# A change to a kernel

A Trainium2 kernel in Tile. Each change is traced through the code before it is run; then its result is given, and at the end why.

## The inputs

From the reference program:

~~~python
D_MODEL = 2048
BATCH = 1
SEQ = 256
DEPTH = 1
N_MIXERS = 3
N_MEM = 256
NORM_EPS = 1e-6
SSD_EXPAND = 2
SSD_INNER = SSD_EXPAND * D_MODEL
SSD_HEADDIM = 64
SSD_HEADS = SSD_INNER // SSD_HEADDIM
SSD_STATE = 128
SSD_GROUPS = 8
SSD_CONV = 4
SSD_CHUNK = 128
SSD_CONV_DIM = SSD_INNER + 2 * SSD_GROUPS * SSD_STATE
SSD_IN_DIM = SSD_INNER + SSD_CONV_DIM + 2 * SSD_HEADS
DT_MIN = 1e-3
DT_MAX = 1e-1
MLSTM_HEADS = 8
MLSTM_QK_DIM = D_MODEL // 2
MLSTM_V_DIM = D_MODEL
MLSTM_QK_HEAD = MLSTM_QK_DIM // MLSTM_HEADS
MLSTM_V_HEAD = MLSTM_V_DIM // MLSTM_HEADS
MLSTM_CHUNK = 128
MLSTM_IN_DIM = 2 * MLSTM_QK_DIM + 2 * MLSTM_V_DIM + 4 * MLSTM_HEADS
RG_WIDTH = D_MODEL
RG_BLOCKS = 8
RG_BLOCK_DIM = RG_WIDTH // RG_BLOCKS
RG_CONV = 4
RG_C = 8.0
RG_A_MIN = 0.9
RG_A_MAX = 0.999
XA_HEADS = 4
XA_HEAD_DIM = D_MODEL // XA_HEADS
FFN_DIM = 5632
FFN_CONV = 3
kernel_name = "bidir_hybrid_ssd_mlstm_rglru_trunk"
~~~

The reference program's inputs, by name, type and shape:

~~~text
x: float32 [1, 256, 2048]
mem: float32 [1, 256, 2048]
mem_norm: float32 [2048]
mix_norm: float32 [1, 2048]
xattn_norm: float32 [1, 2048]
xattn_wq: float32 [1, 2048, 2048]
xattn_wkv: float32 [1, 2048, 4096]
xattn_wo: float32 [1, 2048, 2048]
ffn_norm: float32 [1, 2048]
ffn_w_up: float32 [1, 2048, 11264]
ffn_conv_w: float32 [1, 3, 5632]
ffn_conv_b: float32 [1, 5632]
ffn_w_down: float32 [1, 5632, 2048]
ssd_w_in: float32 [1, 2048, 10368]
ssd_conv_w: float32 [1, 4, 6144]
ssd_conv_b: float32 [1, 6144]
ssd_dt_bias: float32 [1, 2, 64]
ssd_a_log: float32 [1, 2, 64]
ssd_d_skip: float32 [1, 64]
ssd_norm: float32 [1, 4096]
ssd_w_out: float32 [1, 4096, 2048]
mlstm_w_in: float32 [0, 2048, 6176]
mlstm_gate_bias: float32 [0, 4, 8]
mlstm_head_norm: float32 [0, 2048]
mlstm_w_out: float32 [0, 2048, 2048]
rglru_w_in: float32 [0, 2048, 4096]
rglru_conv_w: float32 [0, 4, 2048]
rglru_conv_b: float32 [0, 2048]
rglru_gate_w: float32 [0, 2, 8, 256, 512]
rglru_gate_b: float32 [0, 2, 8, 512]
rglru_lambda: float32 [0, 2, 2048]
rglru_w_out: float32 [0, 2048, 2048]
final_norm: float32 [2048]
~~~

## The kernel

This version passes the check below.

~~~python
from contextlib import ExitStack
import concourse.bass as bass
import concourse.tile as tile
from concourse import mybir
from concourse.masks import make_identity
from concourse._compat import with_exitstack
F32 = mybir.dt.float32
F32R = mybir.dt.float32r
AF = mybir.ActivationFunctionType
ALU = mybir.AluOpType
AX = mybir.AxisListType
P = 128
T = 256
D = 2048
INNER = 4096
GROUPS = 8
FFN = 5632
EPS = 1e-6
HEAD_SCALE = 512.0 ** -0.5
PARAM_WIDTHS = [
    ("g_mix", 16), ("g_xa", 16), ("g_ffn", 16), ("g_mem", 16), ("g_ssd", 32), ("dskip", 32),
    ("conv_w", 192), ("conv_b", 48), ("fconv_w", 132), ("fconv_b", 44), ("dt_bias", 1), ("a_log", 1),
]
PARAM_AT = {}
_at = 0
for _n, _w in PARAM_WIDTHS:
    PARAM_AT[_n] = _at
    _at += _w
NPARAM = _at
@with_exitstack
def kernel_body(
    ctx: ExitStack,
    tc: tile.TileContext,
    x: bass.AP,
    mem: bass.AP,
    params: bass.AP,
    final_norm: bass.AP,
    w_in: bass.AP,
    w_out: bass.AP,
    wq: bass.AP,
    wkv: bass.AP,
    wo: bass.AP,
    w_up: bass.AP,
    w_down: bass.AP,
    out: bass.AP,
):
    nc = tc.nc
    const = ctx.enter_context(tc.tile_pool(name="const", bufs=1))
    dram = ctx.enter_context(tc.tile_pool(name="dram", bufs=1, space=bass.MemoryType.DRAM))
    ring_raw = ctx.enter_context(tc.tile_pool(name="ring_raw", bufs=5))
    ring = ctx.enter_context(tc.tile_pool(name="ring", bufs=4))
    unit_pool = ctx.enter_context(tc.tile_pool(name="unit_pool", bufs=11))
    ps_g = ctx.enter_context(tc.tile_pool(name="ps_g", bufs=2, space=bass.MemoryType.PSUM))
    ps_m = ctx.enter_context(tc.tile_pool(name="ps_m", bufs=4, space=bass.MemoryType.PSUM))
    def sb(pool, shape, tag, dtype=F32, **kw):
        return pool.tile(shape, dtype, tag=tag, name=tag, **kw)
    def psum_g():
        return sb(ps_g, [P, 2, 512], "psg")
    def psum_m():
        return sb(ps_m, [P, 512], "psm")
    par = sb(const, [P, NPARAM], "par")
    nc.gpsimd.dma_start(out=par, in_=params)
    def pcol(name, i=0):
        c = PARAM_AT[name] + i
        return par[:, c:c + 1]
    ident = sb(const, [P, P], "ident")
    make_identity(nc, ident)
    ones = sb(const, [P, P], "ones")
    nc.gpsimd.memset(ones, 1.0)
    tri = sb(const, [P, 2, P], "tri")
    nc.gpsimd.memset(tri, 1.0)
    nc.gpsimd.affine_select(out=tri[:, 0, :], in_=tri[:, 0, :], compare_op=ALU.is_ge, fill=0.0,
                            base=0, pattern=[[1, P]], channel_multiplier=-1)
    nc.gpsimd.affine_select(out=tri[:, 1, :], in_=tri[:, 1, :], compare_op=ALU.is_ge, fill=0.0,
                            base=0, pattern=[[-1, P]], channel_multiplier=1)
    def new_unit():
        both = sb(unit_pool, [P, 4, 2, T], "unit", F32R)
        return both[:, :, 0, :], both[:, :, 1, :], both
    def split_scaled(unit, j, src, gcol):
        hi, lo, _ = unit
        nc.scalar.activation(out=hi[:, j, :], in_=src, func=AF.Identity, scale=gcol)
        nc.vector.scalar_tensor_tensor(out=lo[:, j, :], in0=src, scalar=gcol,
                                       in1=hi[:, j, :].bitcast(F32), op0=ALU.mult, op1=ALU.subtract)
    def split_plain(hi, lo, src):
        nc.scalar.copy(out=hi, in_=src)
        nc.vector.tensor_tensor(out=lo, in0=src, in1=hi.bitcast(F32), op=ALU.subtract)
    def load_raw(wv, k0, cols):
        width = sum(n for _, n in cols)
        kc = 1024 // width
        raw = sb(ring_raw, [P, kc, width], "raw")
        at = 0
        for c0, n in cols:
            nc.sync.dma_start(out=raw[:, :, at:at + n], in_=wv[:, k0:k0 + kc, c0:c0 + n])
            at += n
        return raw
    def load_weights(wv, k0, cols, raw=None):
        width = sum(n for _, n in cols)
        kc = 1024 // width
        if raw is None:
            raw = load_raw(wv, k0, cols)
        hi = sb(ring, [P, kc, width], "w_hi", F32R)
        lo = sb(ring, [P, kc, width], "w_lo", F32R)
        split_plain(hi, lo, raw)
        return hi, lo
    def kview(w):
        return w.rearrange("(kt p) n -> p kt n", p=P)
    def gemm_feat(units, wv, cols, k_first=0, first_raw=None):
        width = sum(n for _, n in cols)
        nft = width // P
        kc = 1024 // width
        nk = 4 * len(units)
        ps = psum_g()
        banks = [ps[:, b, :] for b in range((nft + 1) // 2)]
        for k0 in range(0, nk, kc):
            hi, lo = load_weights(wv, k_first + k0, cols, first_raw if k0 == 0 else None)
            for kk in range(kc):
                kt = k0 + kk
                uh = units[kt // 4][0][:, kt % 4, :]
                ul = units[kt // 4][1][:, kt % 4, :]
                for ft in range(nft):
                    dst = banks[ft // 2][:, (ft % 2) * T:(ft % 2 + 1) * T]
                    wh = hi[:, kk, ft * P:(ft + 1) * P]
                    wl = lo[:, kk, ft * P:(ft + 1) * P]
                    first = kt == 0 and ft % 2 == 0
                    last = kt == nk - 1 and (ft % 2 == 1 or ft == nft - 1)
                    nc.tensor.matmul(dst, wh, uh, start=first, stop=False, skip_group_check=True)
                    nc.tensor.matmul(dst, wh, ul, start=False, stop=False, skip_group_check=True)
                    nc.tensor.matmul(dst, wl, uh, start=False, stop=last, skip_group_check=True)
        return banks
    def gemm_feat_wide(units, wv, cols):
        nk = 4 * len(units)
        ps = psum_g()
        for k0 in range(0, nk, 4):
            hi, lo = load_weights(wv, k0, cols)
            for kk in range(4):
                kt = k0 + kk
                unit = units[kt // 4]
                for ft in range(2):
                    fs = slice(ft * P, (ft + 1) * P)
                    nc.tensor.matmul(ps[:, ft, :], hi[:, kk, fs], unit[2][:, kt % 4].rearrange("p s t -> p (s t)"),
                                     start=(kt == 0), stop=False, skip_group_check=True)
                    nc.tensor.matmul(ps[:, ft, :T], lo[:, kk, fs], unit[0][:, kt % 4, :], start=False,
                                     stop=(kt == nk - 1), skip_group_check=True)
        return ps
    def add_halves(dst, ps):
        nc.scalar.copy(out=dst, in_=ps[:, :, T:])
        nc.vector.tensor_tensor(out=dst, in0=ps[:, :, :T], in1=dst, op=ALU.add)
    def gemm_tok(units, wv, c0, k_first=0):
        nk = 4 * len(units)
        banks = [psum_m() for _ in range(2)]
        for k0 in range(0, nk, 2):
            hi, lo = load_weights(wv, k_first + k0, [(c0, 512)])
            order = [(0, 0), (0, 1), (1, 0), (1, 1)]
            if k0 == nk - 2:
                order = [(0, 0), (1, 0), (0, 1), (1, 1)]
            for kk, tt in order:
                kt = k0 + kk
                uh = units[kt // 4][0][:, kt % 4, tt * P:(tt + 1) * P]
                ul = units[kt // 4][1][:, kt % 4, tt * P:(tt + 1) * P]
                nc.tensor.matmul(banks[tt], uh, hi[:, kk, :], start=(kt == 0), stop=False)
                nc.tensor.matmul(banks[tt], uh, lo[:, kk, :], start=False, stop=False)
                nc.tensor.matmul(banks[tt], ul, hi[:, kk, :], start=False, stop=(kt == nk - 1))
        return banks
    def two(bank):
        return bank.rearrange("p (j t) -> p j t", t=T)
    def rows2(r):
        return r.unsqueeze(1).broadcast_to([P, 2, T])
    def add_square(pool, acc, src2, first):
        if first:
            nc.scalar.activation(out=acc, in_=src2, func=AF.Square)
        else:
            sq = sb(pool, [P, 2, T], "sq")
            nc.scalar.activation(out=sq, in_=src2, func=AF.Square)
            nc.vector.tensor_tensor(out=acc, in0=acc, in1=sq, op=ALU.add)
    def rsqrt_mean(pool, dst, total, n, tags=("rs_v", "rs_s")):
        shape = [dst.shape[0], dst.shape[1]]
        v = sb(pool, shape, tags[0])
        s = sb(pool, shape, tags[1])
        nc.vector.tensor_scalar(out=v, in0=total, scalar1=1.0 / n, scalar2=EPS, op0=ALU.mult, op1=ALU.add)
        nc.scalar.activation(out=s, in_=v, func=AF.Sqrt)
        nc.vector.reciprocal(out=dst, in_=s)
        nc.vector.tensor_tensor(out=v, in0=v, in1=dst, op=ALU.mult)
        nc.vector.tensor_tensor(out=v, in0=v, in1=s, op=ALU.add)
        nc.vector.tensor_scalar(out=v, in0=v, scalar1=0.5, scalar2=None, op0=ALU.mult)
        nc.vector.reciprocal(out=dst, in_=v)
    def inv_rms(pool, acc, dst, n, tags=("rs_v", "rs_s")):
        ps = psum_m()
        nc.tensor.matmul(ps[:, :T], ones, acc[:, 0, :], start=True, stop=False)
        nc.tensor.matmul(ps[:, :T], ones, acc[:, 1, :], start=False, stop=True)
        rsqrt_mean(pool, dst, ps[:, :T], n, tags)
    r_mix = sb(const, [P, T], "r_mix")
    r_ssd = sb(const, [P, T], "r_ssd")
    xT_d = sb(dram, [P, 16, T], "xT_d")
    cum_d = sb(dram, [2, P, P], "cum_d")
    ecum_d = sb(dram, [P, P], "ecum_d")
    w_in_v = kview(w_in)
    units_mix = [new_unit() for _ in range(4)]
    with tc.tile_pool(name="xin", bufs=1) as xin:
        xt = [sb(xin, [P, D], f"x{tt}") for tt in range(2)]
        dt_w = []
        for q4 in range(4):
            if q4 == 2:
                dt_w.append(load_raw(w_in_v, 0, [(10240, P)]))
            for tt in range(2):
                nc.sync.dma_start(out=xt[tt][:, q4 * 512:(q4 + 1) * 512],
                                    in_=x[tt * P:(tt + 1) * P, q4 * 512:(q4 + 1) * 512])
        ss = sb(xin, [P, 2, 4], "x_ss")
        for u in range(4):
            stage = sb(xin, [P, 4, T], "x_stage", bufs=2)
            for jj in range(2):
                ps = psum_m()
                for j in range(2):
                    kt = u * 4 + jj * 2 + j
                    for tt in range(2):
                        nc.tensor.transpose(out=ps[:, j * T + tt * P:j * T + (tt + 1) * P],
                                            in_=xt[tt][:, kt * P:(kt + 1) * P], identity=ident)
                for j in range(2):
                    split_scaled(units_mix[u], jj * 2 + j, two(ps)[:, j, :], pcol("g_mix", u * 4 + jj * 2 + j))
                nc.vector.tensor_copy(out=stage[:, jj * 2:jj * 2 + 2, :], in_=two(ps))
            nc.sync.dma_start(out=xT_d[:, u * 4:(u + 1) * 4, :], in_=stage)
        dt_bank = gemm_feat(units_mix, w_in_v, [(10240, P)], first_raw=dt_w[0])[0]
        for q4 in range(4):
            for tt in range(2):
                junk = sb(xin, [P, 512], "x_junk")
                nc.scalar.activation(out=junk, in_=xt[tt][:, q4 * 512:(q4 + 1) * 512], func=AF.Square,
                                     accum_out=ss[:, tt, q4:q4 + 1])
        tot = sb(xin, [P, 2], "x_tot")
        r_x = sb(xin, [P, 2], "r_x")
        nc.vector.tensor_reduce(out=tot, in_=ss, axis=AX.X, op=ALU.add)
        rsqrt_mean(xin, r_x, tot, D)
        ps = psum_m()
        for tt in range(2):
            rb = sb(xin, [P, P], "r_b", bufs=2)
            nc.vector.tensor_scalar(out=rb, in0=ones, scalar1=r_x[:, tt:tt + 1], scalar2=None, op0=ALU.mult)
            nc.tensor.matmul(ps[:, tt * P:(tt + 1) * P], rb, ident, start=(tt == 0), stop=(tt == 1), skip_group_check=True)
        nc.vector.tensor_copy(out=r_mix, in_=ps[:, :T])
    dt_tok = sb(const, [P, 2, P], "dt_tok")
    ldt_tok = sb(const, [P, 2, P], "ldt_tok")
    off_tok = sb(const, [P, 2, P], "off_tok")
    dx_tok = sb(const, [P, 2, 64], "dx_tok")
    units_y = []
    with tc.tile_pool(name="ssd", bufs=1) as ssd:
        acc_y = sb(ssd, [P, 2, T], "acc_y")
        room = [sb(ssd, [P, 8, T], "r"), sb(ssd, [P, 4, T], "t2", bufs=2)]
        pieces = [room[0][:, i, :] for i in range(8)] + [room[1][:, i, :] for i in range(4)]
        xr = pieces[0]
        nc.vector.tensor_tensor(out=xr, in0=dt_bank[:, :T], in1=r_mix, op=ALU.mult)
        nc.vector.tensor_scalar(out=xr, in0=xr, scalar1=pcol("dt_bias"), scalar2=None, op0=ALU.add)
        ex = pieces[1]
        nc.scalar.activation(out=ex, in_=xr, func=AF.Abs)
        nc.scalar.activation(out=ex, in_=ex, func=AF.Exp, scale=-1.0)
        w1 = pieces[2]
        nc.vector.tensor_scalar(out=w1, in0=ex, scalar1=1.0, scalar2=None, op0=ALU.add)
        lw = pieces[3]
        nc.scalar.activation(out=lw, in_=w1, func=AF.Ln)
        nc.vector.tensor_scalar(out=w1, in0=w1, scalar1=-1.0, scalar2=None, op0=ALU.add)
        eq = pieces[4]
        nc.vector.tensor_scalar(out=eq, in0=w1, scalar1=0.0, scalar2=None, op0=ALU.is_equal)
        nc.vector.tensor_tensor(out=w1, in0=w1, in1=eq, op=ALU.add)
        nc.vector.reciprocal(out=w1, in_=w1)
        nc.vector.tensor_tensor(out=lw, in0=lw, in1=w1, op=ALU.mult)
        nc.vector.tensor_tensor(out=lw, in0=lw, in1=eq, op=ALU.add)
        nc.vector.tensor_tensor(out=lw, in0=lw, in1=ex, op=ALU.mult)
        dtT = pieces[5]
        nc.vector.scalar_tensor_tensor(out=dtT, in0=xr, scalar=0.0, in1=lw, op0=ALU.max, op1=ALU.add)
        a_neg = sb(const, [P, 1], "a_neg")
        nc.scalar.activation(out=a_neg, in_=pcol("a_log"), func=AF.Exp)
        nc.vector.tensor_scalar(out=a_neg, in0=a_neg, scalar1=-1.0, scalar2=None, op0=ALU.mult)
        laT = pieces[6]
        nc.vector.tensor_scalar(out=laT, in0=dtT, scalar1=a_neg, scalar2=None, op0=ALU.mult)
        la_tok = pieces[7].rearrange("p (c l) -> p c l", l=P)
        for src, dst in ((dtT, dt_tok), (laT, la_tok)):
            ps = psum_m()
            for c in range(2):
                nc.tensor.transpose(out=ps[:, c * P:(c + 1) * P], in_=src[:, c * P:(c + 1) * P], identity=ident)
            nc.vector.tensor_copy(out=dst.rearrange("p c h -> p (c h)"), in_=ps[:, :T])
        cumT = pieces[8].rearrange("p (c l) -> p c l", l=P)
        for c in range(2):
            ps = psum_m()
            nc.tensor.matmul(ps[:, :T], la_tok[:, c, :], tri.rearrange("p d l -> p (d l)"), start=True, stop=True)
            nc.vector.tensor_copy(out=cumT[0:64, c, :], in_=ps[0:64, 0:P])
            nc.vector.tensor_copy(out=cumT[64:128, c, :], in_=ps[64:128, P:2 * P])
            nc.sync.dma_start(out=cum_d[c], in_=cumT[:, c, :])
        dec = pieces[9][:, :P]
        for c, end in ((0, P - 1), (1, 0)):
            rows = slice(c * 64, (c + 1) * 64)
            nc.vector.tensor_scalar(out=dec[rows], in0=cumT[rows, c, :], scalar1=cumT[rows, c, end:end + 1],
                                    scalar2=None, op0=ALU.subtract)
            nc.scalar.activation(out=dec[rows], in_=dec[rows], func=AF.Exp, scale=-1.0)
            nc.vector.tensor_tensor(out=dec[rows], in0=dec[rows], in1=dtT[rows, c * P:(c + 1) * P], op=ALU.mult)
        ps = psum_m()
        for c in range(2):
            nc.tensor.transpose(out=ps[:, c * P:(c + 1) * P], in_=cumT[:, c, :], identity=ident)
        nc.vector.tensor_scalar(out=ldt_tok, in0=dt_tok, scalar1=1e-37, scalar2=None, op0=ALU.max)
        nc.scalar.activation(out=ldt_tok, in_=ldt_tok, func=AF.Ln)
        nc.vector.tensor_tensor(out=off_tok.rearrange("p c h -> p (c h)"), in0=ldt_tok.rearrange("p c h -> p (c h)"),
                                in1=ps[:, :T], op=ALU.subtract)
        ecum = pieces[10][:, :P]
        for c in range(2):
            rows = slice((1 - c) * 64, (2 - c) * 64)
            nc.scalar.activation(out=ecum[rows], in_=cumT[rows, c, :], func=AF.Exp)
        nc.sync.dma_start(out=ecum_d, in_=ecum)
        ps = psum_m()
        nc.tensor.transpose(out=ps[:, :P], in_=dec, identity=ident)
        nc.vector.tensor_copy(out=dx_tok.rearrange("p c h -> p (c h)"), in_=ps[:, :P])
        def conv_silu(banks, f0s, dst):
            for b, bank in enumerate(banks):
                s = sb(ssd, [P, 2, T], "cv_s", bufs=2)
                nc.vector.tensor_tensor(out=s, in0=two(bank), in1=rows2(r_mix), op=ALU.mult)
                a = dst[:, 2 * b:2 * b + 2, :]
                for j in range(2):
                    f = f0s[2 * b + j]
                    w = lambda t: pcol("conv_w", f * 4 + t)
                    nc.scalar.activation(out=a[:, j, :], in_=s[:, j, :], func=AF.Identity, scale=w(2), bias=pcol("conv_b", f))
                    for tap, off in ((0, 2), (1, 1)):
                        nc.vector.scalar_tensor_tensor(out=a[:, j, off:], in0=s[:, j, :T - off], scalar=w(tap),
                                                       in1=a[:, j, off:], op0=ALU.mult, op1=ALU.add)
                    nc.vector.scalar_tensor_tensor(out=a[:, j, :T - 1], in0=s[:, j, 1:], scalar=w(3),
                                                   in1=a[:, j, :T - 1], op0=ALU.mult, op1=ALU.add)
                nc.scalar.activation(out=a, in_=a, func=AF.Silu)
        def project(g):
            xs = sb(ssd, [P, 4, T], "xs", bufs=2)
            conv_silu(gemm_feat(units_mix, w_in_v, [(INNER + g * 512, 512)]), [g * 4 + j for j in range(4)], xs)
            bc = sb(ssd, [P, 2, T], "bc", bufs=2)
            conv_silu(gemm_feat(units_mix, w_in_v, [(2 * INNER + g * P, P), (2 * INNER + 1024 + g * P, P)]),
                      [32 + g, 40 + g], bc)
            return xs, bc
        def project_z(g):
            sz = sb(ssd, [P, 4, T], "sz")
            for b, bank in enumerate(gemm_feat(units_mix, w_in_v, [(g * 512, 512)])):
                nc.vector.tensor_tensor(out=sz[:, 2 * b:2 * b + 2, :], in0=two(bank), in1=rows2(r_mix), op=ALU.mult)
                nc.scalar.activation(out=sz[:, 2 * b:2 * b + 2, :], in_=sz[:, 2 * b:2 * b + 2, :], func=AF.Silu)
            return sz
        ecum_v = ecum_d.rearrange("(d g j q) l -> g q d j l", d=2, g=GROUPS, q=2)
        cum_v = cum_d.rearrange("c (d g h) l -> c g d h l", d=2, g=GROUPS)
        def scan_group(g, xs, bc, sz):
            hs = slice(g * 8, (g + 1) * 8)
            er = sb(ssd, [P, 2, 4, P], "er")
            for q in range(2):
                for d in range(2):
                    nc.sync.dma_start(out=er[q * 64:(q + 1) * 64, d], in_=ecum_v[g, q, d].partition_broadcast(64))
            xs_tok = sb(ssd, [P, 2, 512], "xs_tok")
            xsd = sb(ssd, [P, 2, 512], "xsd")
            for c in range(2):
                ps = psum_m()
                for j in range(4):
                    nc.tensor.transpose(out=ps[:, j * P:(j + 1) * P], in_=xs[:, j, c * P:(c + 1) * P], identity=ident)
                nc.scalar.copy(out=xs_tok[:, c, :], in_=ps)
                nc.vector.tensor_tensor(out=xsd[:, c, :].rearrange("p (h f) -> p h f", f=64),
                                        in0=ps.rearrange("p (h f) -> p h f", f=64),
                                        in1=dx_tok[:, c, hs].unsqueeze(2).broadcast_to([P, 8, 64]), op=ALU.mult)
            b_tok = sb(ssd, [P, 2, P], "b_tok")
            ps = psum_m()
            for c in range(2):
                nc.tensor.transpose(out=ps[:, c * P:(c + 1) * P], in_=bc[:, 0, c * P:(c + 1) * P], identity=ident)
            nc.scalar.copy(out=b_tok.rearrange("p c n -> p (c n)"), in_=ps[:, :T])
            st = sb(ssd, [P, 2, 512], "st")
            for c in range(2):
                ps = psum_m()
                nc.tensor.matmul(ps, b_tok[:, c, :], xsd[:, c, :], start=True, stop=True)
                nc.scalar.copy(out=st[:, c, :], in_=ps)
            for c in range(2):
                cl = slice(c * P, (c + 1) * P)
                r = sb(ssd, [P, 2, 8, P], "r")
                nc.sync.dma_start(out=r, in_=cum_v[c, g].partition_broadcast(P))
                ps_cb = psum_m()
                nc.tensor.matmul(ps_cb[:, :P], bc[:, 0, cl], bc[:, 1, cl], start=True, stop=True)
                cb = sb(ssd, [P, 2, P], "cb")
                nc.vector.tensor_tensor(out=cb, in0=ps_cb[:, :P].unsqueeze(1).broadcast_to([P, 2, P]), in1=tri, op=ALU.mult)
                for h in range(8):
                    for d in range(2):
                        hd = d * 64 + g * 8 + h
                        nc.vector.tensor_scalar(out=r[:, d, h, :], in0=r[:, d, h, :], scalar1=off_tok[:, c, hd:hd + 1],
                                                scalar2=ldt_tok[:, c, hd:hd + 1], op0=ALU.add, op1=ALU.min)
                t2 = sb(ssd, [P, 8, P], "t2", bufs=2)
                for d in range(2):
                    nc.scalar.activation(out=r[:, d], in_=r[:, d], func=AF.Exp)
                for d in range(2):
                    nc.vector.tensor_tensor(out=r[:, d], in0=r[:, d],
                                            in1=cb[:, d:d + 1, :].broadcast_to([P, 8, P]), op=ALU.mult)
                nc.vector.tensor_tensor(out=t2, in0=r[:, 0], in1=r[:, 1], op=ALU.add)
                ps_o = psum_m()
                for j in range(4):
                    nc.tensor.matmul(ps_o[:, j * P:(j + 1) * P], st[:, 1 - c, j * P:(j + 1) * P], bc[:, 1, cl],
                                     start=(j == 0), stop=(j == 3), skip_group_check=True)
                ps_y = psum_m()
                for h in range(8):
                    dst = ps_y[(h % 2) * 64:(h % 2 + 1) * 64, (h // 2) * P:(h // 2 + 1) * P]
                    nc.tensor.matmul(dst, xs_tok[:, c, h * 64:(h + 1) * 64], t2[:, h, :],
                                     start=(h < 2), stop=(h >= 6), skip_group_check=True)
                for j in range(4):
                    nc.vector.scalar_tensor_tensor(out=xs[:, j, cl], in0=xs[:, j, cl], scalar=pcol("dskip", g * 4 + j),
                                                   in1=ps_y[:, j * P:(j + 1) * P], op0=ALU.mult, op1=ALU.add)
                yo = er[:, 1 - c]
                nc.vector.tensor_tensor(out=yo, in0=ps_o.rearrange("p (j l) -> p j l", l=P), in1=yo, op=ALU.mult)
                nc.vector.tensor_tensor(out=xs[:, :, cl], in0=xs[:, :, cl], in1=yo, op=ALU.add)
            unit = new_unit()
            for b in range(2):
                bs = slice(2 * b, 2 * b + 2)
                nc.vector.tensor_tensor(out=xs[:, bs, :], in0=xs[:, bs, :], in1=sz[:, bs, :], op=ALU.mult)
                add_square(ssd, acc_y, xs[:, bs, :], g == 0 and b == 0)
                for j in range(2 * b, 2 * b + 2):
                    split_scaled(unit, j, xs[:, j, :], pcol("g_ssd", g * 4 + j))
            units_y.append(unit)
        nxt = project(0)
        for g in range(GROUPS):
            cur = nxt
            if g + 1 < GROUPS:
                nxt = project(g + 1)
            sz = project_z(g)
            scan_group(g, *cur, sz)
        inv_rms(ssd, acc_y, r_ssd, INNER, ("cb", "b_tok"))
    def residual_units(pool, hT, units, wv, u, gname, acc_t, r=None, wide=True):
        unit = new_unit()
        banks = None if wide else gemm_feat(units, wv, [(u * 512, 512)])
        for b in range(2):
            hv = hT[:, u * 4 + 2 * b:u * 4 + 2 * b + 2, :]
            if wide:
                ps = gemm_feat_wide(units, wv, [(u * 512 + b * 256, 256)])
                if r is None:
                    nc.vector.tensor_tensor(out=hv, in0=ps[:, :, T:], in1=hv, op=ALU.add)
                    nc.vector.tensor_tensor(out=hv, in0=ps[:, :, :T], in1=hv, op=ALU.add)
                else:
                    t = sb(pool, [P, 2, T], "res_t", bufs=2)
                    add_halves(t, ps)
                    nc.vector.tensor_tensor(out=t, in0=t, in1=rows2(r), op=ALU.mult)
            else:
                t = sb(pool, [P, 2, T], "res_t", bufs=2)
                nc.vector.tensor_tensor(out=t, in0=two(banks[b]), in1=rows2(r), op=ALU.mult)
            if r is not None:
                nc.vector.tensor_tensor(out=hv, in0=t, in1=hv, op=ALU.add)
            add_square(pool, acc_t, hv, u == 0 and b == 0)
            for j in range(2 * b, 2 * b + 2):
                split_scaled(unit, j, hT[:, u * 4 + j, :], pcol(gname, u * 4 + j))
        return unit
    units_mem = [new_unit() for _ in range(4)]
    with tc.tile_pool(name="memp", bufs=1) as memp:
        mt = []
        for tt in range(2):
            m = sb(memp, [P, D], f"mem{tt}")
            nc.sync.dma_start(out=m, in_=mem[tt * P:(tt + 1) * P, :])
            ss = sb(memp, [P, 4], f"mss{tt}")
            for q4 in range(4):
                junk = sb(memp, [P, 512], "junk")
                nc.scalar.activation(out=junk, in_=m[:, q4 * 512:(q4 + 1) * 512], func=AF.Square,
                                     accum_out=ss[:, q4:q4 + 1])
            rs = sb(memp, [P, 1], f"mrs{tt}")
            tot = sb(memp, [P, 1], f"mtot{tt}")
            nc.vector.tensor_reduce(out=tot, in_=ss, axis=AX.X, op=ALU.add)
            rsqrt_mean(memp, rs, tot, D)
            nc.vector.tensor_scalar(out=m, in0=m, scalar1=rs, scalar2=None, op0=ALU.mult)
            mt.append(m)
        for u in range(4):
            for jj in range(2):
                ps = psum_m()
                for j in range(2):
                    kt = u * 4 + jj * 2 + j
                    for tt in range(2):
                        nc.tensor.transpose(out=ps[:, j * T + tt * P:j * T + (tt + 1) * P],
                                            in_=mt[tt][:, kt * P:(kt + 1) * P], identity=ident)
                for j in range(2):
                    split_scaled(units_mem[u], jj * 2 + j, two(ps)[:, j, :], pcol("g_mem", u * 4 + jj * 2 + j))
    with tc.tile_pool(name="res", bufs=1) as res:
        hT = sb(res, [P, 16, T], "hT")
        r_xa = sb(res, [P, T], "r_xa")
        r_ffn = sb(res, [P, T], "r_ffn")
        nc.sync.dma_start(out=hT, in_=xT_d)
        with tc.tile_pool(name="att", bufs=1) as att:
            w_out_v = kview(w_out)
            units_xa = []
            acc_h = sb(att, [P, 2, T], "acc_h")
            for u in range(4):
                units_xa.append(residual_units(att, hT, units_y, w_out_v, u, "g_xa", acc_h, r_ssd, wide=u >= 2))
            inv_rms(att, acc_h, r_xa, D)
            wkv_v = kview(wkv)
            wq_v = kview(wq)
            units_o = []
            r_col = sb(att, [P, 2], "r_col")
            ps = psum_m()
            for tt in range(2):
                nc.tensor.transpose(out=ps[:, tt * P:(tt + 1) * P], in_=r_xa[:, tt * P:(tt + 1) * P], identity=ident)
            nc.vector.tensor_scalar(out=r_col.unsqueeze(2), in0=ps[:, :T].rearrange("p (c l) -> p c l", l=P)[:, :, 0:1],
                                    scalar1=HEAD_SCALE, scalar2=None, op0=ALU.mult)
            def pair(tag, shape):
                return (sb(att, shape, tag + "_hi", F32R), sb(att, shape, tag + "_lo", F32R))
            def split_banks(dst, banks):
                for b, bank in enumerate(banks):
                    split_plain(dst[0][:, 2 * b:2 * b + 2, :], dst[1][:, 2 * b:2 * b + 2, :], two(bank))
                return dst
            def split_wide(dst, units, wv, c0):
                for b in range(2):
                    t = sb(att, [P, 2, T], "res_t", bufs=2)
                    add_halves(t, gemm_feat_wide(units, wv, [(c0 + b * 256, 256)]))
                    split_plain(dst[0][:, 2 * b:2 * b + 2, :], dst[1][:, 2 * b:2 * b + 2, :], t)
                return dst
            def query(hd):
                return split_wide(pair("q", [P, 4, T]), units_xa, wq_v, hd * 512)
            def key(hd):
                return split_wide(pair("k", [P, 4, T]), units_mem, wkv_v, hd * 512)
            def value(hd):
                v = pair("v", [P, 2, 512])
                for tt, bank in enumerate(gemm_tok(units_mem, wkv_v, D + hd * 512)):
                    split_plain(v[0][:, tt, :], v[1][:, tt, :], bank)
                return v
            def three(out_ap, lhsT, rhs, first, last):
                nc.tensor.matmul(out_ap, lhsT[0], rhs[0], start=first, stop=False, skip_group_check=True)
                nc.tensor.matmul(out_ap, lhsT[0], rhs[1], start=False, stop=False, skip_group_check=True)
                nc.tensor.matmul(out_ap, lhsT[1], rhs[0], start=False, stop=last, skip_group_check=True)
            def weights_of(hd, q, k):
                ps = psum_m()
                for tt in range(2):
                    for j in range(4):
                        three(two(ps)[:, tt, :], [a[:, j, tt * P:(tt + 1) * P] for a in q], [a[:, j, :] for a in k],
                              tt == 0 and j == 0, tt == 1 and j == 3)
                mx = sb(att, [P, 2], "mx")
                nc.vector.tensor_reduce(out=mx, in_=two(ps), axis=AX.X, op=ALU.max)
                nc.vector.scalar_tensor_tensor(out=mx, in0=mx, scalar=-1.0, in1=r_col, op0=ALU.mult, op1=ALU.mult)
                p_t = sb(att, [P, 2, T], "p_t")
                sm = sb(att, [P, 2], "sm")
                for tt in range(2):
                    nc.scalar.activation(out=p_t[:, tt, :], in_=two(ps)[:, tt, :], func=AF.Exp, scale=r_col[:, tt:tt + 1],
                                         bias=mx[:, tt:tt + 1], accum_out=sm[:, tt:tt + 1])
                nc.vector.reciprocal(out=sm, in_=sm)
                for tt in range(2):
                    nc.vector.tensor_scalar(out=p_t[:, tt, :], in0=p_t[:, tt, :], scalar1=sm[:, tt:tt + 1],
                                            scalar2=None, op0=ALU.mult)
                return p_t
            def attend(hd, p_t, v):
                ps = psum_m()
                for mm in range(2):
                    for tt in range(2):
                        nc.tensor.transpose(out=ps[:, mm * T + tt * P:mm * T + (tt + 1) * P],
                                            in_=p_t[:, tt, mm * P:(mm + 1) * P], identity=ident)
                pT = pair("pT", [P, 2, T])
                split_plain(pT[0], pT[1], two(ps))
                banks = []
                for b in range(2):
                    ps = psum_m()
                    for j in range(2):
                        c0 = (2 * b + j) * P
                        for mm in range(2):
                            three(two(ps)[:, j, :], [a[:, mm, c0:c0 + P] for a in v], [a[:, mm, :] for a in pT],
                                  j == 0 and mm == 0, j == 1 and mm == 1)
                    banks.append(ps)
                units_o.append(split_banks(new_unit(), banks))
            q, k, v = query(0), key(0), value(0)
            for hd in range(4):
                p_t = weights_of(hd, q, k)
                if hd < 3:
                    q = query(hd + 1)
                attend(hd, p_t, v)
                if hd < 3:
                    k, v = key(hd + 1), value(hd + 1)
            wo_v = kview(wo)
            units_ffn = []
            acc_f = sb(att, [P, 2, T], "acc_h")
            for u in range(4):
                units_ffn.append(residual_units(att, hT, units_o, wo_v, u, "g_ffn", acc_f))
            inv_rms(att, acc_f, r_ffn, D)
        with tc.tile_pool(name="ffn", bufs=1) as ffn:
            h_tok = sb(ffn, [P, 2, D], "h_tok")
            fn_bc = sb(ffn, [P, D], "fn_bc")
            nc.sync.dma_start(out=fn_bc, in_=final_norm.partition_broadcast(P))
            w_up_v = kview(w_up)
            w_down_v = kview(w_down)
            def ffn_unit(i):
                sg = sb(ffn, [P, 4, T], "sg")
                for b in range(2):
                    s = sb(ffn, [P, 2, T], "f_s", bufs=2)
                    add_halves(s, gemm_feat_wide(units_ffn, w_up_v, [(i * 512 + b * 256, 256)]))
                    nc.vector.tensor_tensor(out=s, in0=s, in1=rows2(r_ffn), op=ALU.mult)
                    a = sb(ffn, [P, 2, T], "f_a")
                    for j in range(2):
                        f = i * 4 + 2 * b + j
                        w = lambda t: pcol("fconv_w", f * 3 + t)
                        nc.scalar.activation(out=a[:, j, :], in_=s[:, j, :], func=AF.Identity, scale=w(1),
                                             bias=pcol("fconv_b", f))
                        nc.vector.scalar_tensor_tensor(out=a[:, j, 1:], in0=s[:, j, :T - 1], scalar=w(0),
                                                       in1=a[:, j, 1:], op0=ALU.mult, op1=ALU.add)
                        nc.vector.scalar_tensor_tensor(out=a[:, j, :T - 1], in0=s[:, j, 1:], scalar=w(2),
                                                       in1=a[:, j, :T - 1], op0=ALU.mult, op1=ALU.add)
                    nc.scalar.activation(out=sg[:, 2 * b:2 * b + 2, :], in_=a, func=AF.Silu)
                unit = new_unit()
                for b in range(2):
                    bs = slice(2 * b, 2 * b + 2)
                    s = sb(ffn, [P, 2, T], "f_s", bufs=2)
                    add_halves(s, gemm_feat_wide(units_ffn, w_up_v, [(FFN + i * 512 + b * 256, 256)]))
                    nc.vector.tensor_tensor(out=s, in0=s, in1=rows2(r_ffn), op=ALU.mult)
                    nc.vector.tensor_tensor(out=s, in0=s, in1=sg[:, bs, :], op=ALU.mult)
                    split_plain(unit[0][:, bs, :], unit[1][:, bs, :], s)
                return unit
            def to_tokens():
                for tt in range(2):
                    for q4 in range(4):
                        ps = psum_m()
                        for j in range(4):
                            nc.tensor.transpose(out=ps[:, j * P:(j + 1) * P],
                                                in_=hT[:, q4 * 4 + j, tt * P:(tt + 1) * P], identity=ident)
                        nc.scalar.copy(out=h_tok[:, tt, q4 * 512:(q4 + 1) * 512], in_=ps)
            units_h = []
            for i in range(6):
                units_h.append(ffn_unit(i))
                if i == 0:
                    to_tokens()
            for n in range(4):
                for tt, bank in enumerate(gemm_tok(units_h, w_down_v, n * 512)):
                    hv = h_tok[:, tt, n * 512:(n + 1) * 512]
                    nc.vector.tensor_tensor(out=hv, in0=bank, in1=hv, op=ALU.add)
            units_h = [ffn_unit(i) for i in range(6, 11)]
            fss = sb(ffn, [P, 2, 4], "fss")
            warm = sb(ffn, [P, 1], "warm")
            nc.vector.tensor_tensor(out=warm, in0=units_h[-1][1][:, 3, 0:1].bitcast(F32),
                                    in1=units_h[-1][1][:, 3, 0:1].bitcast(F32), op=ALU.mult)
            nc.scalar.activation(out=warm, in_=warm, func=AF.Sqrt)
            for n in range(4):
                ns = slice(n * 512, (n + 1) * 512)
                for tt, bank in enumerate(gemm_tok(units_h, w_down_v, n * 512, k_first=24)):
                    hv = h_tok[:, tt, ns]
                    nc.vector.tensor_tensor(out=hv, in0=bank, in1=hv, op=ALU.add)
                    junk = sb(ffn, [P, 512], "f_junk")
                    nc.scalar.activation(out=junk, in_=hv, func=AF.Square, accum_out=fss[:, tt, n:n + 1])
                    if n < 3:
                        nc.vector.tensor_tensor(out=hv, in0=hv, in1=fn_bc[:, ns], op=ALU.mult)
            for tt in range(2):
                frs = sb(ffn, [P, 1], f"frs{tt}")
                ftot = sb(ffn, [P, 1], f"ftot{tt}")
                nc.vector.tensor_reduce(out=ftot, in_=fss[:, tt, :], axis=AX.X, op=ALU.add)
                rsqrt_mean(ffn, frs, ftot, D, (f"rs_v{tt}", f"rs_s{tt}"))
                for n in range(4):
                    ns = slice(n * 512, (n + 1) * 512)
                    hv = h_tok[:, tt, ns]
                    if n == 3:
                        nc.vector.scalar_tensor_tensor(out=hv, in0=hv, scalar=frs, in1=fn_bc[:, ns],
                                                       op0=ALU.mult, op1=ALU.mult)
                    elif n == 1:
                        nc.scalar.activation(out=hv, in_=hv, func=AF.Copy, scale=frs)
                    else:
                        nc.vector.tensor_scalar(out=hv, in0=hv, scalar1=frs, scalar2=None, op0=ALU.mult)
                    nc.sync.dma_start(out=out[tt * P:(tt + 1) * P, ns], in_=hv)
def kernel(**inputs):
    import numpy as _np
    import concourse.bacc as _bacc
    import concourse.tile as _tile
    from concourse import mybir as _mybir
    from concourse.bass_utils import run_bass_kernel_spmd as _run
    def cols(a):
        return _np.asarray(a).reshape(-1, P).T
    def taps(a):
        a = _np.asarray(a)
        return a.reshape(a.shape[0], -1, P).transpose(2, 1, 0).reshape(P, -1)
    dskip = _np.broadcast_to(_np.asarray(inputs["ssd_d_skip"][0]).reshape(64, 1), (64, 64))
    params = _np.ascontiguousarray(_np.concatenate([
        cols(inputs["mix_norm"][0]), cols(inputs["xattn_norm"][0]), cols(inputs["ffn_norm"][0]),
        cols(inputs["mem_norm"]), cols(inputs["ssd_norm"][0]), cols(dskip),
        taps(inputs["ssd_conv_w"][0]), cols(inputs["ssd_conv_b"][0]),
        taps(inputs["ffn_conv_w"][0]), cols(inputs["ffn_conv_b"][0]),
        cols(inputs["ssd_dt_bias"][0]), cols(inputs["ssd_a_log"][0])], axis=1))
    feeds = [
        ("x", inputs["x"][0]), ("mem", inputs["mem"][0]), ("params", params),
        ("final_norm", inputs["final_norm"]), ("w_in", inputs["ssd_w_in"][0]), ("w_out", inputs["ssd_w_out"][0]),
        ("wq", inputs["xattn_wq"][0]), ("wkv", inputs["xattn_wkv"][0]), ("wo", inputs["xattn_wo"][0]),
        ("w_up", inputs["ffn_w_up"][0]), ("w_down", inputs["ffn_w_down"][0]),
    ]
    nc = _bacc.Bacc("TRN2", target_bir_lowering=False, num_devices=1)
    arrays, args = {}, []
    for name, a in feeds:
        a = _np.ascontiguousarray(a)
        arrays[f"in_{name}_dram"] = a
        args.append(nc.dram_tensor(f"in_{name}_dram", a.shape, _mybir.dt.from_np(a.dtype), kind="ExternalInput").ap())
    args.append(nc.dram_tensor("out_0_dram", (T, D), _mybir.dt.float32, kind="ExternalOutput").ap())
    with _tile.TileContext(nc, schedule_with_timeline_sim=True) as tc:
        kernel_body(tc, *args)
    r = _run(nc, [arrays], core_ids=[0])
    return r.results[0]["out_0_dram"].reshape(1, T, D)
~~~

## The check

Each version is built for the chip and then run in the instruction-level simulator with its race detector on. The run must end, and the outputs must be finite and agree with the reference within bounds. A version can fail by a data race, a semaphore race, a deadlock, NaN or inf, wrong values, a read of memory that it has not written, or a refusal by the build. The simulator fills memory that was never written with NaN and refuses most reads of bytes that still belong to an earlier tile. Tile gives a tile its slot at its first write; tiles of one tag take their slots in the order in which the code first writes them, while other ready work may be reordered; a deadlock over slots is found when the kernel is built.

## Change 1, to the kernel above

~~~diff
--- before.py
+++ after.py
@@ -1,4 +1,4 @@
-from contextlib import ExitStack
+from contextlib import ExitStack, nullcontext
 import concourse.bass as bass
 import concourse.tile as tile
 from concourse import mybir
@@ -93,14 +93,18 @@
             nc.sync.dma_start(out=raw[:, :, at:at + n], in_=wv[:, k0:k0 + kc, c0:c0 + n])
             at += n
         return raw
+    ahead = [0]
+    def urgent():
+        return tc.high_priority(offset=ahead[0]) if ahead[0] else nullcontext()
     def load_weights(wv, k0, cols, raw=None):
         width = sum(n for _, n in cols)
         kc = 1024 // width
-        if raw is None:
-            raw = load_raw(wv, k0, cols)
-        hi = sb(ring, [P, kc, width], "w_hi", F32R)
-        lo = sb(ring, [P, kc, width], "w_lo", F32R)
-        split_plain(hi, lo, raw)
+        with urgent():
+            if raw is None:
+                raw = load_raw(wv, k0, cols)
+            hi = sb(ring, [P, kc, width], "w_hi", F32R)
+            lo = sb(ring, [P, kc, width], "w_lo", F32R)
+            split_plain(hi, lo, raw)
         return hi, lo
     def kview(w):
         return w.rearrange("(kt p) n -> p kt n", p=P)
@@ -143,8 +147,9 @@
                                      stop=(kt == nk - 1), skip_group_check=True)
         return ps
     def add_halves(dst, ps):
-        nc.scalar.copy(out=dst, in_=ps[:, :, T:])
-        nc.vector.tensor_tensor(out=dst, in0=ps[:, :, :T], in1=dst, op=ALU.add)
+        with urgent():
+            nc.scalar.copy(out=dst, in_=ps[:, :, T:])
+            nc.vector.tensor_tensor(out=dst, in0=ps[:, :, :T], in1=dst, op=ALU.add)
     def gemm_tok(units, wv, c0, k_first=0):
         nk = 4 * len(units)
         banks = [psum_m() for _ in range(2)]
@@ -235,7 +240,7 @@
             nc.tensor.matmul(ps[:, tt * P:(tt + 1) * P], rb, ident, start=(tt == 0), stop=(tt == 1), skip_group_check=True)
         nc.vector.tensor_copy(out=r_mix, in_=ps[:, :T])
     dt_tok = sb(const, [P, 2, P], "dt_tok")
-    ldt_tok = sb(const, [P, 2, P], "ldt_tok")
+    cum_tok = sb(const, [P, 2, P], "cum_tok")
     off_tok = sb(const, [P, 2, P], "off_tok")
     dx_tok = sb(const, [P, 2, 64], "dx_tok")
     units_y = []
@@ -291,10 +296,10 @@
         ps = psum_m()
         for c in range(2):
             nc.tensor.transpose(out=ps[:, c * P:(c + 1) * P], in_=cumT[:, c, :], identity=ident)
-        nc.vector.tensor_scalar(out=ldt_tok, in0=dt_tok, scalar1=1e-37, scalar2=None, op0=ALU.max)
-        nc.scalar.activation(out=ldt_tok, in_=ldt_tok, func=AF.Ln)
-        nc.vector.tensor_tensor(out=off_tok.rearrange("p c h -> p (c h)"), in0=ldt_tok.rearrange("p c h -> p (c h)"),
-                                in1=ps[:, :T], op=ALU.subtract)
+        nc.vector.tensor_copy(out=cum_tok.rearrange("p c h -> p (c h)"), in_=ps[:, :T])
+        nc.vector.tensor_scalar(out=off_tok, in0=dt_tok, scalar1=1e-37, scalar2=None, op0=ALU.max)
+        nc.scalar.activation(out=off_tok, in_=off_tok, func=AF.Ln)
+        nc.vector.tensor_tensor(out=off_tok, in0=off_tok, in1=cum_tok, op=ALU.subtract)
         ecum = pieces[10][:, :P]
         for c in range(2):
             rows = slice((1 - c) * 64, (2 - c) * 64)
@@ -303,10 +308,11 @@
         ps = psum_m()
         nc.tensor.transpose(out=ps[:, :P], in_=dec, identity=ident)
         nc.vector.tensor_copy(out=dx_tok.rearrange("p c h -> p (c h)"), in_=ps[:, :P])
-        def conv_silu(banks, f0s, dst):
-            for b, bank in enumerate(banks):
+        def conv_silu(cols, f0s, dst):
+            for b, part in enumerate(cols):
                 s = sb(ssd, [P, 2, T], "cv_s", bufs=2)
-                nc.vector.tensor_tensor(out=s, in0=two(bank), in1=rows2(r_mix), op=ALU.mult)
+                add_halves(s, gemm_feat_wide(units_mix, w_in_v, part))
+                nc.vector.tensor_tensor(out=s, in0=s, in1=rows2(r_mix), op=ALU.mult)
                 a = dst[:, 2 * b:2 * b + 2, :]
                 for j in range(2):
                     f = f0s[2 * b + j]
@@ -319,26 +325,23 @@
                                                    in1=a[:, j, :T - 1], op0=ALU.mult, op1=ALU.add)
                 nc.scalar.activation(out=a, in_=a, func=AF.Silu)
         def project(g):
-            xs = sb(ssd, [P, 4, T], "xs", bufs=2)
-            conv_silu(gemm_feat(units_mix, w_in_v, [(INNER + g * 512, 512)]), [g * 4 + j for j in range(4)], xs)
+            xs = sb(ssd, [P, 4, T], "xs", bufs=3)
+            conv_silu([[(INNER + g * 512 + b * 256, 256)] for b in range(2)], [g * 4 + j for j in range(4)], xs)
             bc = sb(ssd, [P, 2, T], "bc", bufs=2)
-            conv_silu(gemm_feat(units_mix, w_in_v, [(2 * INNER + g * P, P), (2 * INNER + 1024 + g * P, P)]),
-                      [32 + g, 40 + g], bc)
+            conv_silu([[(2 * INNER + g * P, P), (2 * INNER + 1024 + g * P, P)]], [32 + g, 40 + g], bc)
             return xs, bc
         def project_z(g):
             sz = sb(ssd, [P, 4, T], "sz")
-            for b, bank in enumerate(gemm_feat(units_mix, w_in_v, [(g * 512, 512)])):
-                nc.vector.tensor_tensor(out=sz[:, 2 * b:2 * b + 2, :], in0=two(bank), in1=rows2(r_mix), op=ALU.mult)
-                nc.scalar.activation(out=sz[:, 2 * b:2 * b + 2, :], in_=sz[:, 2 * b:2 * b + 2, :], func=AF.Silu)
+            for b in range(2):
+                sv = sz[:, 2 * b:2 * b + 2, :]
+                add_halves(sv, gemm_feat_wide(units_mix, w_in_v, [(g * 512 + b * 256, 256)]))
+                nc.vector.tensor_tensor(out=sv, in0=sv, in1=rows2(r_mix), op=ALU.mult)
+                nc.scalar.activation(out=sv, in_=sv, func=AF.Silu)
             return sz
         ecum_v = ecum_d.rearrange("(d g j q) l -> g q d j l", d=2, g=GROUPS, q=2)
         cum_v = cum_d.rearrange("c (d g h) l -> c g d h l", d=2, g=GROUPS)
         def scan_group(g, xs, bc, sz):
             hs = slice(g * 8, (g + 1) * 8)
-            er = sb(ssd, [P, 2, 4, P], "er")
-            for q in range(2):
-                for d in range(2):
-                    nc.sync.dma_start(out=er[q * 64:(q + 1) * 64, d], in_=ecum_v[g, q, d].partition_broadcast(64))
             xs_tok = sb(ssd, [P, 2, 512], "xs_tok")
             xsd = sb(ssd, [P, 2, 512], "xsd")
             for c in range(2):
@@ -349,6 +352,8 @@
                 nc.vector.tensor_tensor(out=xsd[:, c, :].rearrange("p (h f) -> p h f", f=64),
                                         in0=ps.rearrange("p (h f) -> p h f", f=64),
                                         in1=dx_tok[:, c, hs].unsqueeze(2).broadcast_to([P, 8, 64]), op=ALU.mult)
+            for j in range(4):
+                nc.scalar.activation(out=xs[:, j, :], in_=xs[:, j, :], func=AF.Copy, scale=pcol("dskip", g * 4 + j))
             b_tok = sb(ssd, [P, 2, P], "b_tok")
             ps = psum_m()
             for c in range(2):
@@ -359,6 +364,10 @@
                 ps = psum_m()
                 nc.tensor.matmul(ps, b_tok[:, c, :], xsd[:, c, :], start=True, stop=True)
                 nc.scalar.copy(out=st[:, c, :], in_=ps)
+            er = sb(ssd, [P, 2, 4, P], "xsd")
+            for q in range(2):
+                for d in range(2):
+                    nc.sync.dma_start(out=er[q * 64:(q + 1) * 64, d], in_=ecum_v[g, q, d].partition_broadcast(64))
             for c in range(2):
                 cl = slice(c * P, (c + 1) * P)
                 r = sb(ssd, [P, 2, 8, P], "r")
@@ -367,17 +376,16 @@
                 nc.tensor.matmul(ps_cb[:, :P], bc[:, 0, cl], bc[:, 1, cl], start=True, stop=True)
                 cb = sb(ssd, [P, 2, P], "cb")
                 nc.vector.tensor_tensor(out=cb, in0=ps_cb[:, :P].unsqueeze(1).broadcast_to([P, 2, P]), in1=tri, op=ALU.mult)
-                for h in range(8):
-                    for d in range(2):
-                        hd = d * 64 + g * 8 + h
-                        nc.vector.tensor_scalar(out=r[:, d, h, :], in0=r[:, d, h, :], scalar1=off_tok[:, c, hd:hd + 1],
-                                                scalar2=ldt_tok[:, c, hd:hd + 1], op0=ALU.add, op1=ALU.min)
-                t2 = sb(ssd, [P, 8, P], "t2", bufs=2)
                 for d in range(2):
-                    nc.scalar.activation(out=r[:, d], in_=r[:, d], func=AF.Exp)
-                for d in range(2):
+                    hd = d * 64 + g * 8
+                    nc.vector.tensor_tensor(out=r[:, d], in0=r[:, d], op=ALU.min,
+                                            in1=cum_tok[:, c, hd:hd + 8].unsqueeze(2).broadcast_to([P, 8, P]))
+                    for h in range(8):
+                        nc.scalar.activation(out=r[:, d, h, :], in_=r[:, d, h, :], func=AF.Exp,
+                                             bias=off_tok[:, c, hd + h:hd + h + 1])
                     nc.vector.tensor_tensor(out=r[:, d], in0=r[:, d],
                                             in1=cb[:, d:d + 1, :].broadcast_to([P, 8, P]), op=ALU.mult)
+                t2 = sb(ssd, [P, 8, P], "t2", bufs=2)
                 nc.vector.tensor_tensor(out=t2, in0=r[:, 0], in1=r[:, 1], op=ALU.add)
                 ps_o = psum_m()
                 for j in range(4):
@@ -388,9 +396,8 @@
                     dst = ps_y[(h % 2) * 64:(h % 2 + 1) * 64, (h // 2) * P:(h // 2 + 1) * P]
                     nc.tensor.matmul(dst, xs_tok[:, c, h * 64:(h + 1) * 64], t2[:, h, :],
                                      start=(h < 2), stop=(h >= 6), skip_group_check=True)
-                for j in range(4):
-                    nc.vector.scalar_tensor_tensor(out=xs[:, j, cl], in0=xs[:, j, cl], scalar=pcol("dskip", g * 4 + j),
-                                                   in1=ps_y[:, j * P:(j + 1) * P], op0=ALU.mult, op1=ALU.add)
+                nc.vector.tensor_tensor(out=xs[:, :, cl], in0=xs[:, :, cl],
+                                        in1=ps_y.rearrange("p (j l) -> p j l", l=P), op=ALU.add)
                 yo = er[:, 1 - c]
                 nc.vector.tensor_tensor(out=yo, in0=ps_o.rearrange("p (j l) -> p j l", l=P), in1=yo, op=ALU.mult)
                 nc.vector.tensor_tensor(out=xs[:, :, cl], in0=xs[:, :, cl], in1=yo, op=ALU.add)
@@ -403,12 +410,14 @@
                     split_scaled(unit, j, xs[:, j, :], pcol("g_ssd", g * 4 + j))
             units_y.append(unit)
         nxt = project(0)
+        ahead[0] = 500
         for g in range(GROUPS):
             cur = nxt
             if g + 1 < GROUPS:
                 nxt = project(g + 1)
             sz = project_z(g)
             scan_group(g, *cur, sz)
+        ahead[0] = 0
         inv_rms(ssd, acc_y, r_ssd, INNER, ("cb", "b_tok"))
     def residual_units(pool, hT, units, wv, u, gname, acc_t, r=None, wide=True):
         unit = new_unit()
~~~

### Trace

1. The diff, hunk by hunk:
 - the import gains `nullcontext`;
 - `ahead`/`urgent()` wrap `load_weights` (tags `raw`, `w_hi`, `w_lo`) and `add_halves` (PSUM `psg` into SBUF);
 - const tile `ldt_tok` becomes `cum_tok`, same shape, and `off_tok` is built in place;
 - `conv_silu`, `project` and `project_z` go from `gemm_feat` to `gemm_feat_wide`, and `xs` goes to `bufs=3`;
 - `er` moves below `st` and takes tag `xsd`;
 - `xs` is scaled by `dskip` early;
 - the decay becomes min, then Exp with bias, per direction;
 - the `ps_y` add becomes one instruction;
 - `ahead[0]` is 500 over the group loop, then 0.

2. Wide GEMM shapes. The xs call passes `[(INNER + g*512 + b*256, 256)]`: width 256, `kc = 4`, which matches `range(0, nk, 4)` and `hi[:, kk, fs]`. The bc call passes two 128-column pieces, again width 256: ft=0 is B and ft=1 is C. Those match `f0s = [32+g, 40+g]` with b=0, `f0s[2*b+j]`. For xs, b=1 gives f0s[2], f0s[3] and columns 256..511. `units_mix` come from `new_unit()`, so `unit[2][:, kt % 4]` is [P,2,256], flattened to 512 columns.

3. PSUM accumulation. For ft=0, kt=0 the first matmul has `start=True` over all 512 columns of one bank. The lo matmul adds into columns 0..255 with `start=False`, so it finds bits set. ft=1 uses the second bank. At kt=15 the last matmul carries stop. One group per bank, so no `first_mm` clears another group's bits, the hazard the Trainium skill's PSUM page describes. Columns 0..255 hold wh·uh + wl·uh and columns 256..511 hold wh·ul; `add_halves` sums both. The product equals the old three-term one.

4. `add_halves` operands. ACT copies `ps[:, :, T:]` to dst; DVE then reads `ps[:, :, :T]` and dst. One PSUM input only, fp32, and DVE waits on ACT through dst. Can both engines touch one bank at once? The dst dependency puts DVE after ACT. The next GEMM's PE write into that slot waits for the tile's release. Closed.

5. SBUF space, since the pool is near full. Outside `ssd`: units 11×8192 = 90112; raw 5×4096 = 20480; w_hi/w_lo 2×4×4096 = 32768; const about 9.9 KB (`par` 546×4 = 2184, six 1024 B tiles, three of 512, `a_neg`). The `ssd` pool before: acc_y 2048, r 8192, t2 8192, `room[1]` within t2, cv_s 4096, xs 8192, bc 4096, sz 4096, er 4096, xs_tok 4096, xsd 4096, b_tok 1024, st 4096, cb 1024, sq 2048. After: xs is 12288 (+4096) and the er tag is gone (−4096). `cum_tok` replaces `ldt_tok` at 1024 each. The byte delta is exactly zero, so the earlier fit holds. PSUM pools are unchanged: 2×2 + 4 = 8 banks.

6. Shared tag `xsd`, bufs=1. Order of first writes: xsd(0), er(0), xsd(1), er(1)... Does er(0) overwrite xsd(0) too soon? The last readers of xsd(0) are the two `st` matmuls, written above er's `dma_start`, so the slot passes on only after them. No line uses xsd later in the group. xsd(1) waits for er(0)'s last use, the `yo` add at c=1 of group 0. All four er DMAs cover both partition halves and both d before `yo` reads. No stale read.

7. Could the slots deadlock with loads pulled forward? Group 0: project(1) takes three `psg` uses, then project_z(0) two. sz(0) is free. For g=1: project(2) needs xs(2), the third slot, free; bc(2) needs bc(0) released by scan_group(0), which needs sz(0), whose GEMM precedes project(2) in `psg` and ring order. project_z(1)'s `add_halves` first-writes sz(1), waiting on scan_group(0), which needs no ring weight or `psg`. For a middle g=4, xs(5) needs xs(2), finished with scan_group(2); bc(5) needs bc(3), finished with scan_group(3), fed by z(3). Every wait points to earlier code. First writes within `raw`, `w_hi`, `w_lo`, `cv_s`, `sz` keep code order, so priority alone makes no cycle.

8. Sync queue: could an er DMA stall behind an urgent raw load that needs it? A raw load that waits for a slot depends on matmuls of earlier code, and those at worst on scan_group of an earlier group; that er precedes it in dependence, and a slot is only handed on from a release already ordered. No cycle shows in the printed lines.

9. Last trip, units: 4 mix + 8 y = 12 against 11 slots. The y unit of g=7 needs `units_mix[0]` back; its last reader is project_z(7), ahead of scan_group(7). The chain ends.

10. Decay algebra. Old: exp(min(cum_l + ldt − cum_s, ldt)). New: min(cum_l, cum_s) + (ldt − cum_s), which is the same quantity. `cum_tok[:, c, hd:hd+8]` with `hd = d*64 + g*8` matches r's `c g d h l` view; the [P,8] slice broadcasts along l. The Exp bias is a [P,1] fp32 column. The exponent is at most ln dt, so no overflow in masked entries. `off_tok` is max, Ln, then minus `cum_tok`, which is copied from the transposed `cumT` just before. Every `ldt_tok` reader printed is replaced.

11. D-skip. ACT scales `xs[:, j, :]` in place; the transposes into `xs_tok` stand earlier in code, so the write waits for those reads (WAR). Are transposed values unscaled as before? Yes. Later `xs + ps_y` equals the old `xs*dskip + ps_y`, and `ps_y` as "p (j l)" lines up with `xs[:, :, cl]`. `AF.Copy` with a column scale has a twin at the final norm's `scale=frs`.

12. `tc.high_priority(offset=...)` is not defined in the printed lines; no verdict rests on it. It changes order among ready work, while data dependencies stay tracked.

13. Weighing. No race, stale read or changed value was found, and space is byte-neutral. The riskiest new access is er's DMA into the `xsd` slot, closed by the `st` matmuls `nc.tensor.matmul(ps, b_tok[:, c, :], xsd[:, c, :], ...)` preceding it as the old tile's last reads. The residue is a slot cycle under the new priority. The forecast is that it passes.

Verdict before the run: it passes the check (chance of passing: 88 in 100).

### Result

The version passed the check. It also gave the right result on a Trainium2 chip.

## Why change 1 passed

A near version produced NaN or inf:

~~~text
NonfiniteError: dt.float32@r_1843_set+768:[[2048, 128], [1, 128]]_acted has 260 nonfinite elements, 1.5869140625%
~~~

From that version to this one (the hunks that bear on the fault; 10 others are left out):

~~~diff
--- before.py
+++ after.py
@@ -236,4 +241,5 @@
         nc.vector.tensor_copy(out=r_mix, in_=ps[:, :T])
     dt_tok = sb(const, [P, 2, P], "dt_tok")
+    cum_tok = sb(const, [P, 2, P], "cum_tok")
     off_tok = sb(const, [P, 2, P], "off_tok")
     dx_tok = sb(const, [P, 2, 64], "dx_tok")
@@ -291,8 +297,8 @@
         for c in range(2):
             nc.tensor.transpose(out=ps[:, c * P:(c + 1) * P], in_=cumT[:, c, :], identity=ident)
+        nc.vector.tensor_copy(out=cum_tok.rearrange("p c h -> p (c h)"), in_=ps[:, :T])
         nc.vector.tensor_scalar(out=off_tok, in0=dt_tok, scalar1=1e-37, scalar2=None, op0=ALU.max)
         nc.scalar.activation(out=off_tok, in_=off_tok, func=AF.Ln)
-        nc.vector.tensor_tensor(out=off_tok.rearrange("p c h -> p (c h)"), in0=off_tok.rearrange("p c h -> p (c h)"),
-                                in1=ps[:, :T], op=ALU.subtract)
+        nc.vector.tensor_tensor(out=off_tok, in0=off_tok, in1=cum_tok, op=ALU.subtract)
         ecum = pieces[10][:, :P]
         for c in range(2):
@@ -370,11 +378,13 @@
                 nc.vector.tensor_tensor(out=cb, in0=ps_cb[:, :P].unsqueeze(1).broadcast_to([P, 2, P]), in1=tri, op=ALU.mult)
                 for d in range(2):
+                    hd = d * 64 + g * 8
+                    nc.vector.tensor_tensor(out=r[:, d], in0=r[:, d], op=ALU.min,
+                                            in1=cum_tok[:, c, hd:hd + 8].unsqueeze(2).broadcast_to([P, 8, P]))
                     for h in range(8):
-                        hd = d * 64 + g * 8 + h
-                        nc.scalar.activation(out=r[:, d, h, :], in_=r[:, d, h, :], func=AF.Exp, bias=off_tok[:, c, hd:hd + 1])
+                        nc.scalar.activation(out=r[:, d, h, :], in_=r[:, d, h, :], func=AF.Exp,
+                                             bias=off_tok[:, c, hd + h:hd + h + 1])
+                    nc.vector.tensor_tensor(out=r[:, d], in0=r[:, d],
+                                            in1=cb[:, d:d + 1, :].broadcast_to([P, 8, P]), op=ALU.mult)
                 t2 = sb(ssd, [P, 8, P], "t2", bufs=2)
-                for d in range(2):
-                    nc.vector.scalar_tensor_tensor(out=r[:, d], in0=r[:, d], scalar=3e38,
-                                                   in1=cb[:, d:d + 1, :].broadcast_to([P, 8, P]), op0=ALU.min, op1=ALU.mult)
                 nc.vector.tensor_tensor(out=t2, in0=r[:, 0], in1=r[:, 1], op=ALU.add)
                 ps_o = psum_m()
~~~

The easiest place to break was the decay. For d = 0, `tri[:, 0, :]` keeps l ≥ s. In the masked entries l < s the difference cum_l − cum_s is positive, because cum falls as l grows, and the exponent cum_l − cum_s + ln dt can pass what fp32 Exp can hold. The passing kernel takes `op=ALU.min` of `r[:, d]` and `cum_tok` before `func=AF.Exp`, so the exponent min(cum_l, cum_s) + ln dt − cum_s never exceeds ln dt. The later multiply by `cb` then zeroes finite values.

The near version ran Exp on the unclamped sum and clamped only afterwards, with `scalar=3e38` and `op0=ALU.min`. Its message names `r` at offset 768 with row step 2048. Since 768 = 6·128, that is the slice d = 0, h = 6, of 128 × 128 elements; 260 of 16384 is 1.5869 %, the printed share. `_acted` likely marks the Exp output.

The message supplies the deciding rule: a nonfinite result of an activation fails the check, even where a later min and a zero mask would remove it. The arithmetic comes from the code. How the near version fares on a chip was not run.

The trace in hindsight. The forecast was right. Step 10 decided it: it equates the new exponent with the old clamped one and bounds it by ln dt, "so no overflow in masked entries", which is what the near version lacked. The byte count of step 5 (+4096 for `xs`, −4096 for `er`) and the 12 units against 11 slots of step 9 recount correctly. Step 12 left `tc.high_priority` open, since no printed line defines it, and step 8 closed on seeing no cycle. The result settles both: the build found no slot deadlock under the raised priority. Step 13 named the `er` slot as the riskiest access; the overflow bound of step 10 was the riskier place.

To carry over. When a masked exponential is rewritten, check that the exponent is bounded before the Exp for the masked entries too. A clamp or a zero mask after it leaves an inf that the check catches on the way.
